# A change to a kernel

A Trainium2 kernel in raw Bass. Each change is traced through the code before it is run; then its result is given, and at the end why.

## The inputs

From the reference program:

~~~python
D_MODEL = 1024
BATCH = 1
SEQ = 512
DEPTH = 2
DEC_BATCH = 1
DEC_SEQ = 32
PAST_LEN = 256
CHUNK = 64
PLE_DIM = 256
EPS = 1e-6
GM_CHUNK = 128
GM_GROUPS = 8
GM_DIM = D_MODEL
GM_GDIM = GM_DIM // GM_GROUPS
SSM_HEADS = 16
SSM_HEAD_DIM = 64
SSM_DIM = SSM_HEADS * SSM_HEAD_DIM
SSM_GROUPS = 2
SSM_STATE = 128
SSM_CONV = 4
SSM_CONV_DIM = SSM_DIM + 2 * SSM_GROUPS * SSM_STATE
RET_HEADS = 8
RET_DK = 128
RET_DV = 256
RET_QK = RET_HEADS * RET_DK
RET_V = RET_HEADS * RET_DV
ROPE_BASE = 10000.0
D_FF = 2816
FFN_CONV = 3
IN0 = 2 * GM_DIM + SSM_DIM + SSM_CONV_DIM + SSM_HEADS
MIX0 = GM_DIM + SSM_DIM
IN1 = 2 * RET_QK + 2 * RET_V
SPLIT0 = (GM_DIM, 2 * GM_DIM, 2 * GM_DIM + SSM_DIM, 2 * GM_DIM + SSM_DIM + SSM_CONV_DIM)
SPLIT1 = (RET_QK, 2 * RET_QK, 2 * RET_QK + RET_V)
kernel_name = 'chunk_causal_gmlp_ssd_retention_convffn_step'
~~~

The reference program's inputs, by name, type and shape:

~~~text
x_prompt: float32 [1, 512, 1024]
x_sample: float32 [1, 32, 1024]
state_ssm_conv: float32 [1, 3, 1536]
state_ssm: float32 [1, 16, 64, 128]
state_ret: float32 [1, 8, 128, 256]
state_ffn_conv: float32 [2, 1, 2, 2816]
p_prompt: float32 [2, 1, 512, 256]
p_sample: float32 [2, 1, 32, 256]
norm_mix: float32 [2, 1024]
norm_ffn: float32 [2, 1024]
norm_ple: float32 [2, 1024]
norm_final: float32 [1024]
l0_w_in: float32 [1024, 4624]
gm_v_gain: float32 [1024]
gm_w_s: float32 [8, 128, 128]
gm_b_s: float32 [8, 128]
ssm_conv_w: float32 [4, 1536]
ssm_conv_b: float32 [1536]
ssm_dt_bias: float32 [16]
ssm_a_log: float32 [16]
ssm_d: float32 [16]
ssm_norm: float32 [1024]
l0_w_out: float32 [2048, 1024]
l1_w_in: float32 [1024, 6144]
ret_norm: float32 [2048]
l1_w_out: float32 [2048, 1024]
ffn_w_gate: float32 [2, 1024, 2816]
ffn_w_up: float32 [2, 1024, 2816]
ffn_conv_w: float32 [2, 3, 2816]
ffn_conv_b: float32 [2, 2816]
ffn_w_down: float32 [2, 2816, 1024]
ple_w_gate: float32 [2, 1024, 1024]
ple_w_proj: float32 [2, 256, 1024]
~~~

## The kernel

This version passes the check below. Parts that the changes do not touch are left out, as marked.

~~~python
import numpy as np
P = 128
TP, TS = 512, 32
T = TP + TS
HALF = 256
D = 1024
KD = D // P
D_FF = 2816
FT = D_FF // P
FFN_PARTS = (8, 8, 6)
GROUPS = 8
SH, SP_, SN = 16, 64, 128
XBC = (SH * SP_ + 2 * 2 * SN) // P
RH, RDK, RDV = 8, 128, 256
PAST = 256
CH = 128
NC = TP // CH
EPS = 1e-6
RING = 4
# ... lines 20 to 30 left out
    for layer in range(2):
        if layer:
            t += [("heads_a", 30, 8, 1), ("ret_a", 8, 8, 1), ("heads_b", 18, 8, 1), ("ret_b", 8, 8, 1)]
        for part, n in enumerate(FFN_PARTS):
# ... lines 35 to 39 left out
        self.name, self.slabs, self.kt, self.m, self.s0, self.g0 = name, slabs, kt, m, slab0, group0
# ... lines 41 to 49 left out
class At:
    def __init__(self, c, k=0, i=None):
        self.c, self.k, self.i = c, k, i
    def __add__(self, n):
        return At(self.c + n, self.k, self.i)
    def __mul__(self, n):
        return At(self.c * n, self.k * n, self.i)
    def div(self, n):
        assert self.k % n == 0
        return At(self.c // n, self.k // n, self.i)
    def mod(self, n):
        assert self.k % n == 0
        return self.c % n
    @property
    def v(self):
        return self.c if self.i is None or not self.k else self.i * self.k + self.c
def each(eng, count, body, per=4, peel=0, least=3):
    for n in range(peel):
        body(At(n))
    turns = (count - peel) // per
    if turns >= least:
        with eng.Fori(0, turns) as i:
            for j in range(per):
                body(At(peel + j, per, i))
    else:
        turns = 0
    for n in range(peel + turns * per, count):
        body(At(n))
def build(nc, A, O):
# ... lines 79 to 81 left out
    F = mybir.dt.float32
    R = mybir.dt.float32r
# ... lines 84 to 87 left out
    PH, NSLABS = phases()
# ... lines 89 to 99 left out
    with ctx:
        def sb(name, cols, dt=F):
            return ctx.enter_context(nc.sbuf_tensor(name, [P, cols], dt))
        sems = {}
        def sem(name):
            if name not in sems:
                sems[name] = ctx.enter_context(nc.semaphore(name))
            return sems[name]
        x = sb("x", KD * T)
        op_hi, op_lo = [sb("op0_hi", KD * T, R)], [sb("op0_lo", KD * T, R)]
        early = nc.sbuf_base
        op_hi.append(sb("op1_hi", KD * T, R))
        op_lo.append(sb("op1_lo", KD * T, R))
        ARENA = 15200
        arena = sb("arena", ARENA)
        ssq = sb("ssq", T)
        u_g = nc.alloc_sbuf_tensor_at("u_g", [P, KD * T], F, offset=early)
        v_tok = nc.alloc_sbuf_tensor_at("v_tok", [P, GROUPS * VT], F, offset=early + 4 * KD * T)
        SLAB = 8 * P
        w_raw = sb("w_raw", RING * SLAB)
        w_hi = sb("w_hi", RING * SLAB, R)
        w_lo = sb("w_lo", RING * SLAB, R)
        vec = sb("vec", NVEC)
        rstd = sb("rstd", T)
        ident = sb("ident", P)
        ones = sb("ones", P)
# ... lines 126 to 132 stand in the diff
        head_rows = sb("head_rows", 3 * SH)
        a_row = sb("a_row", SH)
        conv_state = sb("conv_state", XBC * 3)
        conv_tail = sb("conv_tail", XBC * 6)
        w_dt = sb("w_dt", 8 * SH)
# ... lines 138 to 143 stand in the diff
            def take(self, n):
                v = arena[:, self.at:self.at + n]
                self.at += n
                assert self.at <= ARENA, self.at
                return v
        V_OVER = GROUPS * VT - KD * T
        bc_tok = arena[:, 0:512]
        NP_ = (NC + 1) * SH
# ... lines 152 to 155 left out
        gain_rows = r.take(D)
        p_a, p_b, p_c = (r.take(NP_) for _ in range(3))
# ... lines 158 to 162 left out
        w_spatial, bs_pad = r.take(D), r.take(D)
        dt_t = r.take(T)
        r = Region(temps)
        x_tok, xs, xsd, y_tok, mix = (r.take(n) for n in (D, D, D, D, 2 * 512))
# ... lines 167 to 177 left out
        p_proj = r.take(KD * T)
        p_raw = p_proj[:, 0:2 * T]
        gate_t = r.take(2 * T)
# ... lines 181 to 195 left out
        proj = ctx.enter_context(nc.psum_tensor("proj", [P, 4, 512], F))
        Q = ctx.enter_context(nc.psum_tensor("Q", [P, 4, 512], F))
        w_loaded = [sem(f"w_loaded{i}") for i in range(RING)]
        w_hi_done, w_lo_done = sem("w_hi_done"), sem("w_lo_done")
        tile_done = sem("tile_done")
        tile_read = sem("tile_read")
        consts_in = sem("consts_in")
        stored = sem("stored")
        def part(buf, n, lo, size, pitch=T):
            if isinstance(n, int):
                return buf[:, n * pitch + lo:n * pitch + lo + size]
            return buf[:, ds((n * pitch + lo).v, size)]
        def col(table, n):
            return vec[:, ds((n + VEC[table]).v, 1)] if not isinstance(n, int) else vec[:, VEC[table] + n:VEC[table] + n + 1]
# ... lines 210 to 213 left out
        def out_prompt(g, rows=P):
            q = g.mod(2)
            return proj[0:rows, 2 * q:2 * q + 2, 0:HALF]
        def out_sample(g, rows=P):
# ... lines 218 to 220 left out
        def nsem(kind):
            return sem("norm_" + kind)
        def ncount(name, kind, n):
            before = NORMS.index(name) * RISES[kind]
            return (n + before).v if isinstance(n, At) else n + before
        def slab(pe, ph, n, ops, ready=None, k0=0, ks=None):
            s = n + ph.s0
            slot = s.mod(RING)
            ks = range(ph.kt) if ks is None else ks
            if 0 in ks:
                pe.wait_ge(w_lo_done, (s + 1).v)
            for m in range(ph.m):
                g = (n * ph.m) + (ph.g0 + m)
                if 0 in ks and (g.k or g.c >= 2):
                    pe.wait_ge(tile_read, (g + -1).v)
                for k in ks:
                    if ready:
                        pe.wait_ge(ready[0], ready[1] + k)
                    lo = slot * SLAB + (k * ph.m + m) * P
                    passes = ((w_hi, op_hi[ops]), (w_hi, op_lo[ops]), (w_lo, op_hi[ops]))
                    for j, (w, o) in enumerate(passes):
                        for half in range(2):
                            size = HALF if half == 0 else HALF + TS
                            at = (k0 + k) * T + half * HALF
                            last = nc.tensor.matmul(proj[:, 2 * g.mod(2) + half, 0:size], w[:, lo:lo + P],
                                                    o[:, at:at + size], start=(k == 0 and j == 0),
                                                    stop=(k == ph.kt - 1 and j == 2))
                if ph.kt - 1 in ks:
                    last.then_inc(tile_done, 1)
        def mean_square(pe, name, free=()):
            pe.wait_ge(nsem("ssq"), ncount(name, "ssq", KD))
            for s_, v_ in free:
                pe.wait_ge(s_, v_)
            nc.tensor.matmul(Q[:, 2, 0:HALF], ones[:, :], ssq[:, 0:HALF], start=True, stop=True)
            nc.tensor.matmul(Q[:, 3, 0:HALF + TS], ones[:, :], ssq[:, HALF:T], start=True, stop=True)\
                .then_inc(nsem("ms"), 1)
        def split_high(act, s):
            width = phase_of(s.c).width
            slot = s.mod(RING)
            act.wait_ge(w_loaded[slot], (s.div(RING) * 16 + 16).v)
            c = slot * SLAB
            nc.scalar.activation(w_hi[:, c:c + width], w_raw[:, c:c + width], ACT.Copy).then_inc(w_hi_done, 1)
        def split_ahead(act, ph, n):
            s = n + ph.s0
            if not n.k and s.c + RING >= NSLABS:
                return
            g = (n * ph.m) + (ph.g0 + ph.m)
            act.wait_ge(tile_done, g.v)
            split_high(act, s + RING)
        def each_ahead(act, ph, body, per=4, peel=0):
            nxt = phase_of(ph.s0 + ph.slabs)
# ... lines 272 to 277 left out
        def act_root(act, name):
            act.wait_ge(nsem("ms"), ncount(name, "ms", 1))
            nc.scalar.activation(rstd_root[:, 0:HALF], Q[:, 2, 0:HALF], ACT.Sqrt, bias=eps[:, 0:1], scale=1.0 / D)
            nc.scalar.activation(rstd_root[:, HALF:T], Q[:, 3, 0:HALF + TS], ACT.Sqrt, bias=eps[:, 0:1],
                                 scale=1.0 / D).then_inc(nsem("root"), 1)
        def dve_rstd(dve, name):
            dve.wait_ge(nsem("root"), ncount(name, "root", 1))
            nc.vector.reciprocal(rstd[:, :], rstd_root[:, :]).then_inc(nsem("rstd"), 1)
            dve.wait_ge(nsem("rstd"), ncount(name, "rstd", 1))
        def act_operand(act, name, n, src):
            gain, ops = NORM[name]
            nc.scalar.activation(part(op_hi[ops], n, 0, T), src, ACT.Copy, scale=col(gain, n))\
                .then_inc(nsem("hi"), 1)
            act_square(act, name, n, src)
        def act_square(act, name, n, src):
            q = n.mod(2)
            if n.k or n.c >= 2:
                act.wait_ge(nsem("ssq"), ncount(name, "ssq", n + -1))
            nc.scalar.activation(sq[:, q * T:(q + 1) * T], src, ACT.Square).then_inc(nsem("sq"), 1)
        def dve_operand(dve, name, n, src):
            gain, ops = NORM[name]
            dve.wait_ge(nsem("hi"), ncount(name, "hi", n + 1))
            nc.vector.scalar_tensor_tensor(out=part(op_lo[ops], n, 0, T), in0=src, scalar=col(gain, n),
                                           in1=part(op_hi[ops], n, 0, T), op0=ALU.mult, op1=ALU.subtract)\
                .then_inc(nsem("lo"), 1)
        def pool_squares(pool, name, before):
            if before:
                pool.wait_ge(nsem("ms"), ncount(before, "ms", 1))
            nc.gpsimd.memset(ssq[:, :], 0.0).then_inc(nsem("zero"), 1)
            pool.wait_ge(nsem("zero"), ncount(name, "zero", 1))
        def pool_square(pool, name, n):
            q = n.mod(2)
            pool.wait_ge(nsem("sq"), ncount(name, "sq", n + 1))
            if n.k or n.c >= 1:
                pool.wait_ge(nsem("ssq"), ncount(name, "ssq", n))
            nc.gpsimd.tensor_tensor(ssq[:, :], ssq[:, :], sq[:, q * T:(q + 1) * T], ALU.add)\
                .then_inc(nsem("ssq"), 1)
        def split_low(pool, s):
            width = phase_of(s.c).width
            c = s.mod(RING) * SLAB
            pool.wait_ge(w_hi_done, (s + 1).v)
            nc.gpsimd.tensor_tensor(w_lo[:, c:c + width], w_raw[:, c:c + width], w_hi[:, c:c + width],
                                    ALU.subtract).then_inc(w_lo_done, 1)
        def low_ahead(pool, ph, n):
            s = n + (ph.s0 + RING)
            if n.k or s.c < NSLABS:
                split_low(pool, s)
        block = ctx.enter_context(nc.Block())
# ... lines 326 to 331 stand in the diff
        SSD_PIECES = ((1, 1, 5, 2, 2),) * NC + ((1, 1, 5, 2, 3),)
        SSD_MIXED = ((), (2,), (3,), (5,), (6,))
        SSD_END = ((1,), (), (4,), (), (7,))
        LAYER = ("n_ffn0", "n_ffn1")
        PLE = ("n_ple0", "n_ple1")
        N_CONSTS = 7
        def heads(eng, head, between, drain=None):
            head("heads_a", At(0), 0)
# ... lines 340 to 348 left out
        def _(sp):
            def load(dst, src):
                sp.dma_start(dst, src).then_inc(consts_in, 16)
            def weights(name, done=0):
                ph = PH[name]
                def one(n):
                    s = n + ph.s0
                    slot = s.mod(RING)
                    if s.k or s.c >= RING:
                        sp.wait_ge(w_lo_done, (s + (1 - RING)).v)
                    src = A["w_" + ph.name][ds(n.v, 1), :, :] if n.k else A["w_" + ph.name][n.c:n.c + 1, :, :]
                    sp.dma_start(w_raw[:, slot * SLAB:slot * SLAB + ph.width],
                                 src.rearrange("a p w -> (a p) w")).then_inc(w_loaded[slot], 16)
# ... lines 362 to 366 left out
            def store(dst, src):
                sp.dma_start(dst, src).then_inc(stored, 16)
# ... lines 369 to 372 left out
            sp.dma_start(vec[:, :], A["vec"]).then_inc(sem("vec_in"), 16)
            for k in range(1, KD, 2):
                sp.dma_start(x[:, k * T:(k + 1) * T], A["x"][:, k * T:(k + 1) * T]).then_inc(sem(f"x_in{k}"), 16)
# ... lines 376 to 380 left out
            sp.dma_start(gain_rows, A["gain_rows"]).then_inc(sem("gain_in"), 16)
# ... lines 382 to 384 left out
            for dst, name in ((w_spatial, "w_spatial"), (bs_pad, "bs_pad")):
                sp.dma_start(dst, A[name]).then_inc(sem("gm_in"), 16)
            sp.dma_start(s_sample, A["ssm_state"]).then_inc(sem("s_in_loaded"), 16)
            weights("v", RING)
# ... lines 389 to 391 left out
            sp.wait_ge(sem("conv_tailed"), XBC)
            store(O["conv_tail"], conv_tail[:, :])
            sp.wait_ge(sem("s_new"), 4 * (NC + 1))
            store(O["ssm_prompt"], s_prompt)
            store(O["ssm_sample"], s_sample)
            for name in ("down00", "gu01"):
                weights(name)
            for layer in range(2):
# ... lines 400 to 403 left out
                    weights("ret_b")
                    weights("gu10")
                    weights("down10")
                    weights("gu11")
                weights(f"down{layer}1")
                weights(f"gu{layer}2")
                weights(f"down{layer}2")
                weights(f"pp{layer}")
# ... lines 412 to 419 stand in the diff
        @block.gpsimd
        def _(pool):
            sub, mul = ALU.subtract, ALU.mult
            def phase(name, job=None, per=4):
                def one(n):
                    low_ahead(pool, PH[name], n)
                    if job:
                        job(n)
                each_ahead(pool, PH[name], one, per)
            pool_squares(pool, "n_in", None)
            for n in range(RING):
# ... lines 431 to 433 left out
            phase("v")
            phase("u")
            phase("xbc")
            low_ahead(pool, PH["outa"], At(0))
# ... lines 438 to 460 left out
            for layer in range(2):
                if layer:
# ... lines 463 to 470 left out
                    heads(pool, head, lambda: phase("ret_a"))
                    pool_squares(pool, "n_ffn1", "n_mix1")
                    phase("ret_b", lambda n: pool_square(pool, "n_ffn1", n))
                off = 0
                for part_, nt in enumerate(FFN_PARTS):
                    gu = PH[f"gu{layer}{part_}"]
                    def gated(n, off=off, gu=gu):
# ... lines 478 to 482 left out
                        pool.wait_ge(tile_read, (n + (gu.g0 - 2)).v)
                        nc.gpsimd.tensor_tensor(fsgr[:, q * T:(q + 1) * T], fsg[:, q * T:(q + 1) * T], rstd[:, :],
                                                mul).then_inc(sem("f_scaled"), 1)
                    phase(f"gu{layer}{part_}", gated)
                    if part_ == 2:
                        pool_squares(pool, PLE[layer], LAYER[layer])
                        phase(f"down{layer}2", lambda n: pool_square(pool, PLE[layer], n))
                    else:
                        phase(f"down{layer}{part_}")
                    off += nt
# ... lines 493 to 499 stand in the diff
                ins = nc.scalar.activation(dst, src, f, **kw)
                if signal:
                    ins.then_inc(sem(signal), 1)
                return ins
            def phase(name, job=None, per=4, peel=0):
                def one(n):
                    split_ahead(act, PH[name], n)
                    if job:
                        job(n)
                each_ahead(act, PH[name], one, per, peel)
            def updated(name, g0):
                def job(n):
                    act.wait_ge(tile_read, (n + (g0 + 1)).v)
# ... lines 513 to 519 left out
            for k in range(KD):
                act.wait_ge(sem(f"x_in{k}"), 16)
                run(part(op_hi[0], k, 0, T), part(x, k, 0, T), ACT.Copy, scale=col("mix0", k)).then_inc(nsem("hi"), 1)
# ... lines 523 to 539 left out
            for n in range(KD):
# ... lines 541 to 543 left out
                else:
                    act.wait_ge(tile_read, PH["v"].g0 + n + 1)
# ... lines 546 to 552 left out
            for n in range(KD):
# ... lines 554 to 556 left out
                act.wait_ge(tile_read, PH["u"].g0 + n + 1)
# ... lines 558 to 579 left out
            def conv_first(n):
# ... lines 581 to 583 left out
                act.wait_ge(tile_read, PH["xbc"].g0 + n + 1)
                run(conv[:, q * (T + 3):(q + 1) * (T + 3)], xpad[:, at:at + T + 3], ACT.Identity, "x_tap",
                    bias=col("ssm_b", n), scale=col("ssm_w", n))
# ... lines 587 to 605 left out
            def chunk(p, rows):
# ... lines 607 to 628 left out
                for half in range(2):
                    act.wait_ge(sem("y_turned"), 2 * p + half + 1)
                    dst = xbc[:, 4 * half * T:4 * (half + 1) * T].rearrange("p (f t) -> p f t", f=4)
                    src = four(Q[:, half, :])
# ... lines 633 to 651 left out
            for layer in range(2):
                if layer:
# ... lines 654 to 664 left out
                    def turn4(h):
                        act.wait_ge(sem("r_state"), (h * 5 + 5).v)
                        for name, src in (("ret_prompt", s_hist[:, (NC - 1) * RDV:]), ("ret_sample", s_out)):
                            dst = O[name][ds(h.v, 1), :, :].rearrange("a p e -> (a p) e") if h.k else O[name][h.c, :, :]
                            act.dma_start(dst, src).then_inc(sem("ret_stored"), 16)
# ... lines 670 to 677 left out
                    def head(name, h, h0):
                        n = (h + -h0) * 6
                        g0 = n + PH[name].g0
# ... lines 681 to 683 left out
                        last = not h.k and h.c == RH - 1
                        for r_ in range(6):
# ... lines 686 to 698 left out
                            act_wait = (g0 + (r_ + 1)).v
                            if r_ < 2:
                                act.wait_ge(tile_read, act_wait)
# ... lines 702 to 705 left out
                            elif r_ >= 4:
                                act.wait_ge(tile_read, act_wait)
                                gt = g_s[:, (r_ - 4) * T:(r_ - 3) * T]
# ... lines 709 to 713 left out
                    heads(act, head, lambda: phase("ret_a"), drain)
# ... lines 715 to 717 left out
                for part_, nt in enumerate(FFN_PARTS):
                    gu = PH[f"gu{layer}{part_}"]
                    def gate_up(n, off=off, gu=gu):
# ... lines 721 to 734 left out
                        else:
                            act.wait_ge(tile_read, (n + (gu.g0 + 1)).v)
# ... lines 737 to 739 left out
                    if layer == 0 and part_ == 0:
                        act.wait_ge(stored, 16 * 3)
# ... lines 742 to 747 left out
                    if part_ == 2:
                        act.wait_ge(sem(f"p_in{layer}"), 16)
                        run(op_hi[HID[layer]][:, 6 * T:8 * T], p_raw, ACT.Copy, "p_hi")
                        down = PH[f"down{layer}2"]
                        phase(down.name, updated(PLE[layer], down.g0))
                    else:
                        phase(f"down{layer}{part_}")
                    off += nt
                phase(f"pp{layer}")
                act_root(act, PLE[layer])
                nxt = ("n_mix1", "n_out")[layer]
                def gate_job(n):
                    q = n.mod(2)
                    act.wait_ge(tile_read, (n + (PH[f"gate{layer}"].g0 + 1)).v)
                    gt = gate_t[:, q * T:(q + 1) * T]
                    run(gt, gt, ACT.Sigmoid, "g_sig")
                    act.wait_ge(sem("gate_added"), (n + (1 + layer * KD)).v)
                    if layer == 0:
# ... lines 766 to 773 stand in the diff
            def mm(out, w, o, start=True, stop=True):
                return nc.tensor.matmul(out, w, o, start=start, stop=stop)
            def phase(name, ops, ready=None, per=4, hook=None, k0=0, start=0):
                ph = PH[name]
                def one(n):
                    slab(pe, ph, n, ops, ready, k0)
                    if hook and not n.k and n.c == 0:
                        hook()
                each(pe, ph.slabs, one, per, peel=4 if hook else 0, least=2)
            def norm(name):
                def hook():
                    mean_square(pe, name)
                return hook
            def v_turn(g):
# ... lines 788 to 792 left out
                if g == 1:
                    pe.wait_ge(nsem("root"), ncount("n_in", "root", 1))
# ... lines 795 to 797 left out
                nc.tensor.transpose(Q[0:TS, 2 * q + 1, 0:P], v[:, TP:T], ident[:, :]).then_inc(sem("v_turned"), 1)
            def first_slab():
                def one_pass(w, o, j, signal):
                    for k in range(KD):
                        if signal:
                            pe.wait_ge(signal, k + 1)
                        for half in range(2):
                            size = HALF if half == 0 else HALF + TS
                            at = k * T + half * HALF
                            last = mm(proj[:, half, 0:size], w[:, k * P:(k + 1) * P], o[:, at:at + size],
# ... lines 808 to 813 left out
                one_pass(w_hi, op_hi[0], 0, nsem("hi"))
                one_pass(w_hi, op_lo[0], 1, nsem("lo"))
                pe.wait_ge(w_lo_done, 1)
                one_pass(w_lo, op_hi[0], 2, None).then_inc(tile_done, 1)
# ... lines 818 to 829 left out
            pe.wait_ge(tile_read, DT_GROUP - 1)
            pe.wait_ge(sem("wdt_lo"), 1)
            qd_ = DT_GROUP % 2
            for k in range(KD):
                for j, (w, o) in enumerate(((w_dt_hi, op_hi[0]), (w_dt_hi, op_lo[0]), (w_dt_lo, op_hi[0]))):
                    for half in range(2):
                        size = HALF + TS * half
                        at = k * T + half * HALF
                        last = mm(proj[0:SH, 2 * qd_ + half, 0:size], w[:, k * SH:(k + 1) * SH], o[:, at:at + size],
                                  start=(k == 0 and j == 0), stop=(k == KD - 1 and j == 2))
            last.then_inc(tile_done, 1)
            def spatial(g):
# ... lines 842 to 845 left out
                bias = bs_pad[:, g * P:(g + 1) * P]
# ... lines 847 to 854 left out
            def cs_sums():
# ... lines 856 to 858 left out
                mm(Q[:, 2, 128 + NC * SH:128 + NP_], ones[0:TS, :], da[0:TS, NC * SH:NP_]).then_inc(sem("cs_mm"), 1)
            for n in range(KD):
# ... lines 861 to 863 left out
                elif n == 1:
                    pe.wait_ge(tile_read, DT_GROUP + 1)
                    pe.wait_ge(sem("gm_sq"), KD - 1)
                    pe.wait_ge(sem("v_gained"), KD - 1)
                    for c in range(NC + 1):
                        rows = CH if c < NC else TS
                        last = nc.tensor.transpose(Q[0:rows, 0, c * SH:(c + 1) * SH], dt_t[0:SH, c * CH:c * CH + rows],
# ... lines 871 to 891 left out
            def chunk(p, rows):
                c = NC if p == 0 else p - 1
                cols = lambda f: xbc[:, f * T + c * CH:f * T + c * CH + rows]
# ... lines 895 to 901 left out
                for half in range(2):
                    for f in range(4):
                        last = nc.tensor.transpose(Q[0:rows, half, f * P:(f + 1) * P], cols(4 * half + f), ident[:, :])
# ... lines 905 to 909 left out
                for g in range(2):
                    last = mm(Q[0:rows, 2, 256 + g * P:256 + g * P + rows], cols(8 + g), cols(10 + g))
                last.then_inc(sem("x_turned"), 1)
                def rows_of_cs(b):
# ... lines 914 to 918 left out
                    for j in range(4):
                        h = hc + 4 * b + j
                        last = mm(Q[0:rows, bank, j * P:j * P + rows], da[0:rows, h:h + 1].broadcast_to([rows, rows]),
                                  tri[0:rows, 0:rows])
                    last.then_inc(sem("cs_rows"), 1)
                def diagonal(b):
# ... lines 925 to 927 left out
                    for j in range(4):
                        h = 4 * b + j
                        m = mix[0:rows, (b % 2) * 512 + j * P:(b % 2) * 512 + j * P + rows]
                        last = mm(Q[0:rows, b // 2, (h % 8) * SP_:(h % 8 + 1) * SP_], m,
# ... lines 932 to 955 left out
                for half in range(2):
                    pe.wait_ge(sem("y_full"), 2 * p + half + 1)
                    for f in range(4):
                        last = nc.tensor.transpose(Q[:, half, f * P:f * P + rows],
# ... lines 960 to 967 left out
            phase("outb", 1, (nsem("lo"), ncount("n_yb", "lo", 1)), hook=norm("n_yb"))
            for layer in range(2):
                if layer:
                    def turn1(h):
                        pe.wait_ge(sem("r_kq"), (h * 2 + 2).v)
                        pe.wait_ge(sem("r_mix"), (h * 4 + 1).v)
                        for c in range(NC):
                            t = slice(c * CH, (c + 1) * CH)
                            last = mm(Q[:, 0, t], k_t[:, t], q_t[:, t])
                        last.then_inc(sem("r_scores"), 1)
                        mm(Q[0:TS, 1, 0:TS], k_t[:, TP:T], q_t[:, TP:T])
                        nc.tensor.transpose(Q[0:TS, 1, P:2 * P], k_t[:, TP:T], ident[:, :])
                        for c in range(NC):
                            t = slice(c * CH, (c + 1) * CH)
                            last = nc.tensor.transpose(Q[:, 2, t], k_t[:, t], ident[:, :])
                        last.then_inc(sem("r_kturn"), 1)
                    def turn2(h):
# ... lines 985 to 989 left out
                        for e in range(2):
                            last = nc.tensor.transpose(Q[0:TS, 1, e * P:(e + 1) * P], v_t[:, e * T + TP:(e + 1) * T],
                                                       ident[:, :])
                        last.then_inc(sem("r_vturn"), 1)
                    def turn3(h):
# ... lines 995 to 1000 left out
                        mm(Q[:, 1, 0:RDV], k_tok[0:TS, NC * RDK:], rv_tok[0:TS, NC * RDV:]).then_inc(sem("r_kv"), 1)
                    def turn4(h):
# ... lines 1003 to 1010 left out
                        mm(out, qd[:, TP:T], s_in, start=False).then_inc(sem("r_y"), 1)
                    def turn5(h):
# ... lines 1013 to 1017 left out
                        for e in range(2):
                            at = NC * RDV + e * P
                            last = nc.tensor.transpose(Q[:, 1, e * TS:(e + 1) * TS], yn[0:TS, at:at + P],
                                                       ident[0:TS, 0:TS])
                        last.then_inc(sem("r_yturn"), 1)
                    turns = (turn1, turn2, turn3, turn4, turn5)
                    def head(name, h, h0):
                        n = (h + -h0) * 6
                        first = not h.k and h.c == 0
                        last = not h.k and h.c == RH - 1
                        for r_ in range(6):
# ... lines 1029 to 1036 left out
                            slab(pe, PH[name], n + r_, 1, (nsem("lo"), ncount("n_mix1", "lo", 1)) if first and r_ == 0 else None)
# ... lines 1038 to 1040 left out
                    def early(n, ks):
                        slab(pe, PH["ret_b"], At(n), 0, ready_b, ks=ks)
# ... lines 1043 to 1050 left out
                    heads(pe, head, lambda: phase("ret_a", 0, (sem("r_mlo"), 1)), drain)
# ... lines 1052 to 1055 left out
                off = 0
                for part_, nt in enumerate(FFN_PARTS):
                    if part_ == 0:
                        phase(f"gu{layer}0", 1 - HID[layer], (nsem("lo"), ncount(LAYER[layer], "lo", 1)), hook=norm(LAYER[layer]))
                    else:
                        phase(f"gu{layer}{part_}", 1 - HID[layer])
                    phase(f"down{layer}{part_}", HID[layer], (sem("f_lo"), layer * FT + off + 1))
                    off += nt
# ... lines 1064 to 1071 stand in the diff
            stt = nc.vector.scalar_tensor_tensor
            dve_rstd(dve, "n_mix1")
            nc.vector.memset(mv, 1.0)
            nc.vector.memset(token[:, 0:1], 0.0).then_inc(sem("r_mix"), 1)
            dve.wait_ge(sem("tables_in"), 16 * 6)
            def table(b, h):
                return b[:, ds((h * CH).v, CH)] if h.k else b[:, h.c * CH:(h.c + 1) * CH]
            def turn1(h):
                over = lambda b: b.unsqueeze(1).broadcast_to([P, NC, CH])
# ... lines 1081 to 1086 left out
                nc.vector.tensor_scalar(k_tok[0:TS, NC * RDK:], Q[0:TS, 1, P:2 * P], col("kdec_s", h)[0:TS, :], None,
# ... lines 1088 to 1091 left out
            def turn3(h):
# ... lines 1093 to 1095 left out
                for c in range(1, NC):
                    dve.wait_ge(sem("r_state"), (h * 5 + c).v)
                    stt(out=s_hist[:, c * RDV:(c + 1) * RDV], in0=s_hist[:, (c - 1) * RDV:c * RDV],
                        scalar=col("g_chunk", h), in1=Q[:, 2 + c // 2, (c % 2) * RDV:(c % 2 + 1) * RDV],
                        op0=mul, op1=add).then_inc(sem("r_state"), 1)
# ... lines 1101 to 1103 left out
            def turn4(h):
# ... lines 1105 to 1119 left out
                nc.vector.reciprocal(sd, sd).then_inc(sem("r_norm"), 1)
# ... lines 1121 to 1138 left out
            def rope(h, r_, g):
# ... lines 1140 to 1142 left out
                dve.wait_ge(tile_read, (g + 1).v)
# ... lines 1144 to 1146 left out
                tt(dst, dst, rot_sw, add).then_inc(sem("r_kq"), 1)
            def head(name, h, h0):
# ... lines 1149 to 1152 left out
                last = not h.k and h.c == RH - 1
# ... lines 1154 to 1173 left out
            heads(dve, head, lambda: each(dve, KD, lambda n: add_to_x(group("ret_a", n), n)), drain)
            def last(n):
                add_to_x(group("ret_b", n), n)
                dve_operand(dve, "n_ffn1", n, part(x, n, 0, T))
            each(dve, KD, last)
        @block.vector
        def _(dve):
            add, sub, mul = ALU.add, ALU.subtract, ALU.mult
            tt = nc.vector.tensor_tensor
            stt = nc.vector.scalar_tensor_tensor
            def scaled(g, dst, signal=None, rows=P, factor=None, f_at=0):
                by = rstd if factor is None else factor
                dve.wait_ge(tile_done, (g + 1).v)
                a = tt(two(dst(0, TP)), out_prompt(g, rows), two(by[0:rows, f_at:f_at + TP]), mul)
                if signal:
                    a.then_inc(sem(signal), 1)
                tt(dst(TP, TS), out_sample(g, rows), by[0:rows, f_at + TP:f_at + T], mul).then_inc(tile_read, 1)
            def add_to_x(g, n):
                dve.wait_ge(tile_done, (g + 1).v)
                tt(two(part(x, n, 0, TP)), out_prompt(g), two(part(x, n, 0, TP)), add)
                tt(part(x, n, TP, TS), out_sample(g), part(x, n, TP, TS), add).then_inc(tile_read, 1)
# ... lines 1195 to 1200 stand in the diff
                nc.vector.memset(pad[rows, :, TP:VT], 0.0).then_inc(sem("v_padded"), 1)
            dve.wait_ge(sem("vec_in"), 16)
            for k in range(KD):
                dve_operand(dve, "n_in", At(k), part(x, k, 0, T))
            def v_raw(n):
                dve.wait_ge(tile_done, n + 1)
                b = v_buf[:, n * T:(n + 1) * T]
                nc.vector.tensor_copy(two(b[:, 0:TP]), out_prompt(At(n)))
                nc.vector.tensor_copy(b[:, TP:T], out_sample(At(n))).then_inc(tile_read, 1)
            dve.wait_ge(nsem("zero"), 1)
            for k in range(KD):
                q = k % 2
                dve.wait_ge(nsem("sq"), k + 1)
                if k:
                    dve.wait_ge(nsem("ssq"), k)
                tt(ssq[:, :], ssq[:, :], sq[:, q * T:(q + 1) * T], add).then_inc(nsem("ssq"), 1)
            v_raw(0)
            v_raw(1)
            dve_rstd(dve, "n_in")
            for n in range(2):
                b = v_buf[:, n * T:(n + 1) * T]
                dve.wait_ge(tile_read, n + 1)
                tt(b, b, rstd[:, :], mul).then_inc(sem("v_scaled"), 1)
# ... lines 1224 to 1253 left out
            spread = lambda row: row.unsqueeze(1).broadcast_to([P, NC + 1, SH])
            def dt_bias():
# ... lines 1256 to 1260 left out
                tt(by_head(dt_b), by_head(dt_b), spread(head_rows[:, 0:SH]), add).then_inc(sem("dt_bias"), 1)
# ... lines 1262 to 1357 left out
            def chunk(p, rows):
# ... lines 1359 to 1398 left out
                for g in range(2):
                    half = slice(g * 512, (g + 1) * 512)
# ... lines 1401 to 1403 left out
                for g in range(2):
                    half = slice(g * 512, (g + 1) * 512)
# ... lines 1406 to 1412 left out
                for g in range(2):
                    dve.wait_ge(sem("st_mm"), 2 * p + g + 1)
                    dve.wait_ge(sem("s_new"), 4 * p + g + 1)
                    half = slice(g * 512, (g + 1) * 512)
# ... lines 1417 to 1431 left out
            def outb_body(n):
                scaled(group("outb", n), lambda c, w: z_buf[:, c:c + w])
                dve.wait_ge(tile_read, (group("outb", n) + 1).v)
                tt(part(x, n, 0, T), part(x, n, 0, T), z_buf[:, 0:T], add).then_inc(sem("outb_added"), 1)
                dve_operand(dve, "n_ffn0", n, part(x, n, 0, T))
            each(dve, KD, outb_body)
            for layer in range(2):
# ... lines 1439 to 1446 left out
                for part_, nt in enumerate(FFN_PARTS):
                    gu = f"gu{layer}{part_}"
                    def gate_up(n, off=off, gu=gu):
                        t = n.div(2) + (off + layer * FT)
                        q = n.div(2).mod(2)
                        if n.mod(2) == 0:
# ... lines 1453 to 1462 left out
                            for tap in range(3):
                                dve.wait_ge(sem("f_steps"), (t * 5 + (2 + tap)).v)
                                src = gpad[:, at + tap:at + tap + T + 2]
                                w = col(f"fw{layer}", t + (tap - layer) * FT)
                                if tap == 0:
                                    dve.wait_ge(tile_read, (group(gu, n) + 1).v)
# ... lines 1469 to 1472 left out
                        else:
# ... lines 1474 to 1477 left out
                            gate = fsgr[:, q * T:(q + 1) * T]
                            tt(two(h[:, 0:TP]), out_prompt(g_), two(gate[:, 0:TP]), mul)
                            tt(h[:, TP:T], out_sample(g_), gate[:, TP:T], mul).then_inc(tile_read, 1)
# ... lines 1481 to 1487 left out
                    else:
# ... lines 1489 to 1491 left out
                        def last_down(n):
                            add_to_x(group(down, n), n)
                            dve_operand(dve, PLE[layer], n, part(x, n, 0, T))
                        each(dve, KD, last_down)
                    off += nt
                def pp_body(n):
                    for m in range(2):
                        g_ = n * 2 + (PH[f"pp{layer}"].g0 + m)
                        f = n * 2 + m
                        dve.wait_ge(tile_done, (g_ + 1).v)
                        nc.vector.tensor_copy(two(part(p_proj, f, 0, TP)), out_prompt(g_))
                        nc.vector.tensor_copy(part(p_proj, f, TP, TS), out_sample(g_)).then_inc(tile_read, 1)
                each(dve, 4, pp_body)
                dve_rstd(dve, PLE[layer])
                nxt = ("n_mix1", "n_out")[layer]
                def gate_body(n):
                    q = n.mod(2)
                    gt = gate_t[:, q * T:(q + 1) * T]
                    scaled(group(f"gate{layer}", n), lambda c, w: gt[:, c:c + w])
                    dve.wait_ge(sem("g_sig"), (n + (1 + layer * KD)).v)
                    tt(gt, gt, part(p_proj, n, 0, T), mul).then_inc(sem("g_mul"), 1)
                    dve.wait_ge(sem("g_mul"), (n + (1 + layer * KD)).v)
# ... lines 1514 to 1524 stand in the diff
    from concourse.bass_utils import run_bass_kernel_spmd
    a = {k: np.asarray(v) for k, v in inputs.items()}
    def tokens(prompt, sample):
        both = np.concatenate([prompt, sample], 0)
        return both.T.reshape(-1, P, T).transpose(1, 0, 2).reshape(P, -1)
    def features(v):
        v = v.reshape(-1, v.shape[-1] // P, P)
# ... lines 1532 to 1538 left out
    arrays["w_u"], arrays["w_v"] = slabs(w0[:, 0:D], 8), slabs(w0[:, D:2 * D], 8)
    arrays["w_z"] = slabs(w0[:, 2 * D:3 * D], 8)
    arrays["w_xbc"] = slabs(w0[:, 3 * D:3 * D + XBC * P], 8)
    arrays["w_dt"] = w0[:, 3 * D + XBC * P:].reshape(KD, P, SH).transpose(1, 0, 2).reshape(P, -1)
    arrays["w_outa"], arrays["w_outb"] = slabs(a["l0_w_out"][0:D], 8), slabs(a["l0_w_out"][D:], 8)
    q, k, v, g = (slabs(w, 8) for w in (w1[:, 0:D], w1[:, D:2 * D], w1[:, 2 * D:4 * D], w1[:, 4 * D:6 * D]))
# ... lines 1545 to 1548 left out
    for layer in range(2):
        off = 0
        for part, nt in enumerate(FFN_PARTS):
            cols = slice(off * P, (off + nt) * P)
# ... lines 1553 to 1571 left out
    scale = f32(RDK) ** f32(-0.5)
# ... lines 1573 to 1590 left out
    rows = np.concatenate([a["ssm_dt_bias"], a["ssm_a_log"], a["ssm_d"]])
# ... lines 1592 to 1603 left out
    A = {n: nc.dram_tensor("in_" + n, v.shape, mybir.dt.float32, kind="ExternalInput").ap() for n, v in arrays.items()}
    O = {n: nc.dram_tensor("out_" + n, s, mybir.dt.float32, kind="ExternalOutput").ap() for n, s in outs.items()}
# ... lines 1606 to 1615 left out
~~~

## The check

Each version is built for the chip and then run in the instruction-level simulator with its race detector on. The run must end, and the outputs must be finite and agree with the reference within bounds. A version can fail by a data race, a semaphore race, a deadlock, NaN or inf, wrong values, a read of memory that it has not written, or a refusal by the build. The simulator fills memory that was never written with NaN and refuses most reads of bytes that still belong to an earlier tile.

## Change 1, to the kernel above

~~~diff
--- before.py
+++ after.py
@@ -126,7 +126,8 @@
         tri = sb("tri", P)
         neg = sb("neg", P)
         sq = sb("sq", 2 * T)
-        eps = sb("eps", 1)
+        eps_pad = sb("eps", 2 * NC + 3)
+        eps = eps_pad[:, 0:1]
         token = sb("token", 2)
         ffn_state = sb("ffn_state", 2 * FT * 2)
         ffn_tail = sb("ffn_tail", 2 * FT * 4)
@@ -138,6 +139,7 @@
         w_dt_hi = sb("w_dt_hi", 8 * SH, R)
         w_dt_lo = sb("w_dt_lo", 8 * SH, R)
         rstd_root = sq[:, 0:T]
+        r_tok, zeros = eps_pad[:, 1:NC + 2], eps_pad[:, NC + 2:2 * NC + 3]
         class Region:
             def __init__(self, at=0):
                 self.at = at
@@ -326,6 +328,9 @@
         NORM = {"n_in": ("mix0", 0), "n_yb": ("ssm_norm", 1), "n_ffn0": ("ffn0", 0), "n_ple0": ("ple0", 0),
                 "n_mix1": ("mix1", 1), "n_ffn1": ("ffn1", 1), "n_ple1": ("ple1", 1)}
         HID = (1, 0)
+        Y_POOL = 3
+        LAST_TILE = KD - 1
+        HALVES = ((0, HALF, (0, 1)), (HALF, HALF + TS, (2, 3, 4)))
         U_FIRST = 4
         WARM = 8
         V_SCALED = {1: (0, 1, 2), 3: (3, 4, 5), 4: (6, 7)}
@@ -412,8 +417,8 @@
                 weights(f"gate{layer}")
             sp.wait_ge(sem("f_tailed"), 2 * FT)
             store(O["ffn_tail"], ffn_tail[:, :])
-            for k in range(KD):
-                sp.wait_ge(sem("y_out"), k + 1)
+            for k in range(Y_POOL, KD):
+                sp.wait_ge(sem("y_out"), KD - Y_POOL + k - Y_POOL + 1)
                 store(O["y"][:, k * T:(k + 1) * T], p_proj[:, k * T:(k + 1) * T])
             sp.wait_ge(stored, 16 * (4 + KD))
             sp.wait_ge(sem("gm_v_out"), 16)
@@ -493,7 +498,17 @@
                 phase(f"pp{layer}")
                 nxt = ("n_mix1", "n_out")[layer]
                 pool_squares(pool, nxt, PLE[layer])
-                phase(f"gate{layer}", lambda n: pool_square(pool, nxt, n))
+                if layer == 0:
+                    phase("gate0", lambda n: pool_square(pool, nxt, n))
+            for n in range(LAST_TILE):
+                low_ahead(pool, PH["gate1"], At(n))
+                pool_square(pool, "n_out", At(n))
+            pool.wait_ge(sem("x_scaled"), Y_POOL)
+            for half, (lo, size, chunks) in enumerate(HALVES):
+                pool.wait_ge(sem("r_copied"), half + 1)
+                for k in range(Y_POOL):
+                    nc.gpsimd.tensor_tensor(part(p_proj, k, lo, size), part(x, k, lo, size), rstd[:, lo:lo + size], mul)\
+                        .then_inc(sem("y_pool"), 1)
         @block.scalar
         def _(act):
             def run(dst, src, f, signal=None, **kw):
@@ -766,8 +781,38 @@
                         act_operand(act, nxt, n, part(x, n, 0, T))
                     else:
                         act_square(act, nxt, n, part(x, n, 0, T))
-                phase(f"gate{layer}", gate_job)
-                act_root(act, nxt)
+                        if n.c < Y_POOL:
+                            act.wait_ge(nsem("sq"), ncount(nxt, "sq", n + 1))
+                            xg = part(x, n, 0, T)
+                            run(xg, xg, ACT.Copy, "x_scaled", scale=col("final", n))
+                if layer == 0:
+                    phase("gate0", gate_job)
+                    act_root(act, nxt)
+                else:
+                    for n in range(LAST_TILE):
+                        split_ahead(act, PH["gate1"], At(n))
+                        gate_job(At(n))
+            at = LAST_TILE % 2 * T
+            act.wait_ge(nsem("ssq"), ncount("n_out", "ssq", LAST_TILE - 1))
+            for half, (lo, size, chunks) in enumerate(HALVES):
+                act.wait_ge(sem("last_out"), half + 1)
+                gt = gate_t[:, at + lo:at + lo + size]
+                run(gt, gt, ACT.Sigmoid, "last_sig")
+                if half == 0:
+                    act.wait_ge(sem("last_added"), 1)
+                    run(sq[:, at + lo:at + lo + size], part(x, LAST_TILE, lo, size), ACT.Square, "last_sq")
+            run(token[:, 1:2], eps[:, :], ACT.Sqrt)
+            for half, (lo, size, chunks) in enumerate(HALVES):
+                act.wait_ge(sem("last_ms"), half + 1)
+                r = slice(chunks[0], chunks[-1] + 1)
+                nc.scalar.activation(r_tok[:, r], Q[:, half, r], ACT.Sqrt, bias=eps[:, 0:1], scale=1.0 / D)\
+                    .then_inc(sem("last_root"), 1)
+            for half, (lo, size, chunks) in enumerate(HALVES):
+                act.wait_ge(sem("r_spread"), half + 1)
+                run(rstd[:, lo:lo + size], Q[:, 2 + half, 0:size], ACT.Copy, "r_copied")
+            for k in range(Y_POOL):
+                act.wait_ge(sem("y_pool"), Y_POOL + k + 1)
+                act.dma_start(O["y"][:, k * T:(k + 1) * T], p_proj[:, k * T:(k + 1) * T]).then_inc(stored, 16)
             act.wait_ge(sem("ret_stored"), 1 + 32 * RH)
         @block.tensor
         def _(pe):
@@ -1064,8 +1109,51 @@
                 pe.wait_ge(sem("p_lo"), layer + 1)
                 phase(f"pp{layer}", HID[layer], k0=6)
                 mean_square(pe, PLE[layer])
-                phase(f"gate{layer}", 1 - HID[layer], (nsem("lo"), ncount(PLE[layer], "lo", 1)))
-            mean_square(pe, "n_out")
+                ready = (nsem("lo"), ncount(PLE[layer], "lo", 1))
+                if layer == 0:
+                    phase("gate0", 1 - HID[0], ready)
+                else:
+                    for n in range(LAST_TILE):
+                        slab(pe, PH["gate1"], At(n), 1 - HID[1], ready if n == 0 else None)
+            def last_slab():
+                ph, ops = PH["gate1"], 1 - HID[1]
+                g = ph.g0 + LAST_TILE
+                lo = (ph.s0 + LAST_TILE) % RING * SLAB
+                pe.wait_ge(w_lo_done, ph.s0 + LAST_TILE + 1)
+                pe.wait_ge(tile_read, g - 1)
+                passes = ((w_hi, op_hi[ops]), (w_hi, op_lo[ops]), (w_lo, op_hi[ops]))
+                for half, (at, size, chunks) in enumerate(HALVES):
+                    for k in range(KD):
+                        for j, (w, o) in enumerate(passes):
+                            last = mm(proj[:, 2 * (g % 2) + half, 0:size], w[:, lo + k * P:lo + (k + 1) * P],
+                                      o[:, k * T + at:k * T + at + size], start=(k == 0 and j == 0),
+                                      stop=(k == KD - 1 and j == 2))
+                    last.then_inc(sem("last_half"), 1)
+            def token_sums(half, chunks, src, at):
+                for c in chunks:
+                    rows = CH if c < NC else TS
+                    mm(Q[0:rows, half, c:c + 1], src[:, at + c * CH:at + c * CH + rows], ones[:, 0:1], start=False,
+                       stop=False)
+            def spread(half, chunks):
+                pe.wait_ge(sem("last_rstd"), half + 1)
+                for c in chunks:
+                    rows = CH if c < NC else TS
+                    to = (c - chunks[0]) * CH
+                    last = mm(Q[:, 2 + half, to:to + rows], r_tok[0:rows, c:c + 1].broadcast_to([rows, P]),
+                              ident[0:rows, 0:rows])
+                last.then_inc(sem("r_spread"), 1)
+            last_slab()
+            pe.wait_ge(sem("zeros_set"), 1)
+            pe.wait_ge(nsem("ssq"), ncount("n_out", "ssq", LAST_TILE))
+            for half, (at, size, chunks) in enumerate(HALVES):
+                cols = slice(chunks[0], chunks[-1] + 1)
+                mm(Q[:, half, cols], ident[:, :], zeros[:, cols], stop=False)
+                token_sums(half, chunks, ssq, 0)
+                pe.wait_ge(sem("last_sq"), half + 1)
+                token_sums(half, chunks, sq, LAST_TILE % 2 * T)
+                mm(Q[:, half, cols], ident[:, :], zeros[:, cols], start=False).then_inc(sem("last_ms"), 1)
+            for half, (at, size, chunks) in enumerate(HALVES):
+                spread(half, chunks)
         def retention_dve(dve, scaled, add_to_x, group):
             add, sub, mul = ALU.add, ALU.subtract, ALU.mult
             tt = nc.vector.tensor_tensor
@@ -1195,6 +1283,7 @@
             def group(name, n):
                 return (At(n) if isinstance(n, int) else n) + PH[name].g0
             nc.vector.memset(rstd[:, :], 0.0).then_inc(sem("warm"), 1)
+            nc.vector.memset(zeros, 0.0).then_inc(sem("zeros_set"), 1)
             nc.vector.memset(eps[:, :], EPS).then_inc(sem("eps_set"), 1)
             pad = v_tok[:, :].rearrange("p (g e) -> p g e", g=GROUPS)
             for rows in (slice(TS, 2 * TS), slice(2 * TS, P)):
@@ -1514,11 +1603,45 @@
                     tt(part(x, n, 0, T), part(x, n, 0, T), gt, add).then_inc(sem("gate_added"), 1)
                     if layer == 0:
                         dve_operand(dve, nxt, n, part(x, n, 0, T))
-                each(dve, KD, gate_body)
-            dve_rstd(dve, "n_out")
-            for k in range(KD):
-                stt(out=part(p_proj, k, 0, T), in0=part(x, k, 0, T), scalar=col("final", k), in1=rstd[:, :],
-                    op0=mul, op1=mul).then_inc(sem("y_out"), 1)
+                each(dve, KD if layer == 0 else LAST_TILE, gate_body)
+            at = LAST_TILE % 2 * T
+            q = (PH["gate1"].g0 + LAST_TILE) % 2
+            def last_out(half):
+                lo, size, _ = HALVES[half]
+                dve.wait_ge(sem("last_half"), half + 1)
+                tt(gate_t[:, at + lo:at + lo + size], proj[:, 2 * q + half, 0:size], rstd[:, lo:lo + size], mul)\
+                    .then_inc(sem("last_out"), 1)
+            def last_add(half):
+                lo, size, _ = HALVES[half]
+                gt = gate_t[:, at + lo:at + lo + size]
+                xt = part(x, LAST_TILE, lo, size)
+                dve.wait_ge(sem("last_sig"), half + 1)
+                tt(gt, gt, part(p_proj, LAST_TILE, lo, size), mul).then_inc(sem("last_mul"), 1)
+                dve.wait_ge(sem("last_mul"), half + 1)
+                tt(xt, xt, gt, add).then_inc(sem("last_added"), 1)
+            def last_rstd(half):
+                _, _, chunks = HALVES[half]
+                r = r_tok[:, chunks[0]:chunks[-1] + 1]
+                dve.wait_ge(sem("last_root"), half + 1)
+                nc.vector.reciprocal(r, r).then_inc(sem("last_rstd"), 1)
+            def outputs(half, tiles):
+                lo, size, _ = HALVES[half]
+                dve.wait_ge(sem("r_copied"), half + 1)
+                for k in tiles:
+                    stt(out=part(p_proj, k, lo, size), in0=part(x, k, lo, size), scalar=col("final", k),
+                        in1=Q[:, 2 + half, 0:size], op0=mul, op1=mul).then_inc(sem("y_out"), 1)
+            last_out(0)
+            last_add(0)
+            last_out(1)
+            last_add(1)
+            dve.wait_ge(sem("last_added"), 2)
+            lo, size, _ = HALVES[1]
+            xt = part(x, LAST_TILE, lo, size)
+            tt(sq[:, at + lo:at + lo + size], xt, xt, mul).then_inc(sem("last_sq"), 1)
+            last_rstd(0)
+            last_rstd(1)
+            outputs(0, range(Y_POOL, KD))
+            outputs(1, range(Y_POOL, KD))
 def kernel(**inputs):
     import concourse.bacc as bacc
     import concourse.mybir as mybir
~~~

### Trace

1. Diff in order.
- `eps` becomes column 0 of `eps_pad`, 2*4+3 = 11 columns. `r_tok` is columns 1..5 and `zeros` is 6..10.
- Constants: `Y_POOL`=3, `LAST_TILE`=7, and `HALVES` = (0,256,chunks 0-1) and (256,288,chunks 2-4).
- SP stores y tiles 3..7 on `y_out`.
- Pool replaces the gate1 phase with seven trips, then writes `p_proj` tiles 0..2 (`y_pool`).
- ACT scales x tiles 0..2 in place (`x_scaled`), then handles the last tile by halves, the roots, the `rstd` copy and three y stores.
- PE runs seven gate1 slabs, `last_slab`, token sums in Q banks 0 and 1, and spreads in Q banks 2 and 3.
- DVE sets `zeros`, runs seven gate bodies, then the last tile, reciprocals and outputs.

2. Space and names. Growth is 40 bytes per partition. The printed tensors reach about 206 KiB without `vec`, whose width `NVEC` is in left-out lines, so the total cannot be formed. `eps[:, :]` and `eps[:, 0:1]` remain legal slices. The three slices cover 0, 1..5 and 6..10 without overlap.

3. Weight ring in gate1. Are slabs lost by running only n=0..6? `split_ahead` and `low_ahead` act only while s0+n+4 < `NSLABS`. Gate1 is the final phase of 8 slabs, so n=0..3 prepare slabs 4..7. `last_slab` waits `w_lo_done` for s0+8, given by the split at n=3. Trip 7 had no work there. `ready` only at n=0 suffices, because its k=7 wait already covers all eight `lo` increments.

4. The proj banks. `last_slab` waits `tile_read` ≥ g-1, so tile n=5, the previous user of this pair, has been read. Half 0 fills bank 2q and signals `last_half` 1, so DVE reads bank 2q while PE writes 2q+1. Each bank has its own start at k=0, j=0, and the matmul carrying the increment completes after its predecessors, since the Trainium skill's TensorE page says matmuls finish in program order. The last tile raises neither `tile_done` nor `tile_read`, and no printed wait asks for it: ACT, Pool and DVE trips all stop at n=6.

5. Last-tile cycle. DVE: `last_out(0)` needs `last_half` 1. ACT sigmoid gives `last_sig` 1. DVE multiplies and adds, `last_added` 1. ACT squares half 0, `last_sq` 1. DVE `last_out(1)` needs only `last_half` 2; ACT then gives `last_sig` 2; DVE gives `last_added` 2 and squares half 1, `last_sq` 2. No wait points forward, so this part ends.

6. Can `last_sq` ≥ 1 be met by the DVE increment? DVE reaches its square only after `last_sig` 2, which ACT issues behind its half 0 square. ScalarE is strict FIFO by the Trainium skill's PSUM page, and the attached increments fire on completion. The first increment is always ACT's.

7. `sq` slot 1 (columns 544..1087) was last used for n=5. ACT waits `ssq` base+6, meaning Pool has consumed n=5, before any `last_sig`; DVE's write comes after `last_sig` 2. Pool may still read slot 0 for n=6, and nothing writes slot 0 any more because `rstd_root` is unused here. PE waits `ssq` base+7 before reading the sums of tiles 0..6; tile 7 comes from `sq`. All eight tiles are counted once.

8. Token sums. The first matmul, ident by `zeros`, starts the group and writes 128 partitions × columns 0..1, or 2..4 in bank 1. It sets the bits and zero data there. Each `src.T @ ones[:, 0:1]` then adds into [rows,1]. For c=4 rows is 32, so partitions 32..127 keep zero, not old data. No second start falls in the bank before the stop matmul, which adds zero. ACT reads all 128 partitions after `last_ms`: every byte is written, and the root of zero plus eps is finite. `zeros_set` covers the zeros, and bank 0 is read while PE writes bank 1.

9. Roots to rows. ACT writes `r_tok` 0..1, then 2..4; DVE takes reciprocals in place after `last_root`. `spread` gives out[m,n] = sum over k of r_tok[k]·ident[k,n] = r_tok[n]. Half 1 fills 0..127, 128..255 and 256..287, that is 288 columns. The stationary broadcast has the same form as `da[...]broadcast_to`. Several starts in one bank clear bits only, and nothing accumulates. DVE issues `last_rstd(0)` after `last_out(1)`, so ACT's overwrite of `rstd` half 0 cannot precede the old `rstd` reads.

10. Q bank 2: PE writes it after `last_rstd` 1, long after ACT's PLE root read, which feeds the gate's `rstd`. ACT copies it, then DVE reads after `r_copied` 1. Meanwhile ACT may read bank 3, a different bank. DVE reads bank 3 only after `r_copied` 2. Each `stt` has one PSUM tensor input. No collision pair is left.

11. x tiles 0..2. ACT scales tile n after `gate_added` and after its own square (`sq` wait). The `n.c` test is under the layer 1 branch with plain `At(n)`. Pool multiplies by `rstd` after `x_scaled` 3; DVE's outputs touch only tiles 3..7, so the gain is applied once everywhere. Pool operands are SBUF only.

12. `p_proj` overwrites. Tiles 0..2 were read by gate bodies before `last_out`; Pool writes after `r_copied`. Tile 7 is read by `last_add` and written later on DVE, with ACT, PE and `last_rstd` waits between.

13. Stores. `y_out` for k=3 asks 5+0+1 = 6, for k=7 asks 10: five half 0 and then k-2 half 1 increments. `y_pool` asks 4, 5, 6 for k=0..2. `stored` totals 4+5+3 = 12 = 4+KD, so the final SP wait demands all of them. ACT's earlier wait at 48 precedes its own stores, and the fourth SP store depends on `f_tailed`, which needs both layers.

14. The removed `mean_square`, `act_root` and `dve_rstd` for n_out carried `ms`, `root` and `rstd` counts of the final norm; n_out has no successor norm in the printed calls, so no waiter loses its count.

15. Weighing: the riskiest new access is the shared `last_sq` handoff into the open group in Q bank 0, closed by `dve.wait_ge(sem("last_sig"), half + 1)`. The remaining doubt is unseen `NVEC` space. The forecast is a pass.

Verdict before the run: it passes the check (chance of passing: 85 in 100).

### Result

The version passed the check. It also gave the right result on a Trainium2 chip.

## Why change 1 passed

A near version deadlocked:

~~~text
DeadlockException: Deadlock detected!
simulate(): machine quiescent with 18 timeline(s) still parked — deadlock:
  core 0 I-13586: parked on SemWait { wait: SyncWait { sync_type: semaphore, id: 105, ant_name: Some("w_lo_done"), wait_mode: sem_ge_imm, wait_value: Some(273), wait_reg: None }, receive_overhead_ns: 12 }
  core 0 I-1633: parked on SemWait { wait: SyncWait { sync_type: semaphore, id: 133, ant_name: Some("norm_sq"), wait_mode: sem_ge_imm, wait_value: Some(61), wait_reg: None }, receive_overhead_ns: 8 }
[cut]
~~~

From that version to this one:

~~~diff
--- before.py
+++ after.py
@@ -502,4 +502,5 @@
                     phase("gate0", lambda n: pool_square(pool, nxt, n))
             for n in range(LAST_TILE):
+                low_ahead(pool, PH["gate1"], At(n))
                 pool_square(pool, "n_out", At(n))
             pool.wait_ge(sem("x_scaled"), Y_POOL)
~~~

The place most easily broken is the weight supply after Pool's gate1 `phase` was replaced by a written-out loop. The old phase called `low_ahead` on every trip. The new loop must do so itself, and `low_ahead(pool, PH["gate1"], At(n))` does: trips 0 to 3 run `split_low` for the phase's slabs 4 to 7, and the `s.c < NSLABS` test makes trips 4 to 6 empty.

The near version lacks only that line. Slabs 0 to 3 had been split during the phase before, so PE ran four slabs and stopped on the fifth. The message shows I-13586 parked on `w_lo_done` at 273, likely `slab` with n=4. I-1633 is parked on `norm_sq` at 61, likely Pool's `pool_square` for tile 4. That square needs ACT's tile 4, which needs `gate_added` from DVE, which needs PE's fifth slab. After the earlier phases Pool makes no other printed call that raises `w_lo_done`, so nothing could end the wait.

The rule is from the code: `slab` waits for `w_lo_done` ≥ s+1, and only `split_low` raises it. With the line, `last_slab`'s wait for s0+8 is met too.

The trace in hindsight. The forecast was right. Step 3 decided it: it checked both `split_ahead` and `low_ahead` over the shortened loop. Its words "given by the split at n=3" leave open which split is meant: ACT's split raises `w_hi_done`, and Pool's `split_low`, called by `low_ahead` at n=3, raises `w_lo_done`. That Pool call is exactly what the near version lacks. Recounted and right: `y_out` waits 6 to 10, twelve stores, about 206 KiB without `vec`. Steps 2 and 12 rested partly on left-out lines; the result settles the open doubt on `NVEC` space.

To carry over. When a helper-driven phase is replaced by an explicit loop, list every call the helper made on each engine, here `low_ahead` and `split_ahead`, and check that the shortened loop still raises each semaphore to the last value that a consumer awaits.
